# A change to a kernel

A Trainium2 kernel in raw Bass. Each change is traced through the code before it is run; then its result is given, and at the end why.

## The inputs

From the reference program:

~~~python
D_MODEL = 1024
BATCH = 1
SEQ = 4096
DEPTH = 1
DEC_BATCH = 8
DEC_SEQ = 16
PAST_LEN = 1024
CHUNK = 64
SSD_WIDTH = D_MODEL // 2
SSD_HEAD_DIM = 64
SSD_HEADS = SSD_WIDTH // SSD_HEAD_DIM
SSD_GROUPS = 2
SSD_HEADS_PER_GROUP = SSD_HEADS // SSD_GROUPS
SSD_STATE = 128
CONV_WIDTH = 4
CONV_DIM = SSD_WIDTH + 2 * SSD_GROUPS * SSD_STATE
GMLP_WIDTH = D_MODEL - SSD_WIDTH
GMLP_GROUPS = 8
GMLP_GROUP_DIM = GMLP_WIDTH // GMLP_GROUPS
GMLP_CHUNK = 128
IN_PROJ = SSD_WIDTH + CONV_DIM + SSD_HEADS + 2 * GMLP_WIDTH
N_EXPERT_GROUPS = 4
EXPERTS_PER_GROUP = 8
N_EXPERTS = N_EXPERT_GROUPS * EXPERTS_PER_GROUP
TOP_K_IN_GROUP = 2
D_EXPERT = 256
MOE_BLOCK = 128
EPS = 1e-6
kernel_name = "hybrid_ssd_gmlp_hmoe_stream_step"
~~~

The reference program's inputs, by name, type and shape:

~~~text
x_prompt: float32 [1, 4096, 1024]
x_sample: float32 [8, 16, 1024]
cache_conv: float32 [1, 8, 3, 1024]
state_ssm: float32 [1, 8, 8, 64, 128]
norm1_g: float32 [1, 1024]
w_in: float32 [1, 1024, 2568]
conv_w: float32 [1, 4, 1024]
conv_b: float32 [1, 1024]
dt_bias: float32 [1, 8]
a_log: float32 [1, 8]
d_skip: float32 [1, 8]
ssm_norm_g: float32 [1, 512]
ln_v_g: float32 [1, 512]
ln_v_b: float32 [1, 512]
w_spatial: float32 [1, 8, 128, 128]
b_spatial: float32 [1, 8, 128]
w_out: float32 [1, 1024, 1024]
norm2_g: float32 [1, 1024]
w_router_group: float32 [1, 1024, 4]
b_router_group: float32 [1, 4]
w_router_expert: float32 [1, 1024, 32]
b_router_expert: float32 [1, 32]
w_gate: float32 [1, 32, 1024, 256]
w_up: float32 [1, 32, 1024, 256]
w_down: float32 [1, 32, 256, 1024]
final_norm_g: float32 [1024]
~~~

## The kernel

This version passes the check below. Parts that the changes do not touch are left out, as marked.

~~~python
from contextlib import ExitStack
import concourse.bass as bass
from concourse import mybir
F32 = mybir.dt.float32
I32 = mybir.dt.int32
U32 = mybir.dt.uint32
ALU = mybir.AluOpType
ACT = mybir.ActivationFunctionType
AX = mybir.AxisListType
P = 128
D = 1024
KD = D // P
SEQ = 4096
NP = SEQ // P
NT = NP + 1
T = NT * P
SB, SL = 8, 16
H, HD = 8, 64
G, N = 2, 128
W = H * HD
CD = W + 2 * G * N
CB = CD // P
CW = 4
INP = W + CD + H + 2 * W
COL_Z, COL_X, COL_DT, COL_GU, COL_GV = 0, W, W + CD, W + CD + H, W + CD + H + W
NG, EG = 4, 8
NE = NG * EG
DE = 256
NR = NG + NE
R_G1, R_CBIAS, R_CW = 0, KD, KD + CB
R_BSP = R_CW + CW * CB
# ... lines 32 to 38 stand in the diff
BIG = 1e30
class Steps:
    def __init__(self, eng, sem, fence=lambda n, k: None):
        self.eng, self.sem, self.base, self.n, self.fence = eng, sem, 0, 0, fence
    def inc(self, ins):
        self.n += 1
        ins.then_inc(self.sem, 1)
# ... lines 46 to 52 left out
        self.before, self.per_turn = self.base + self.n, per_turn
# ... lines 54 to 58 left out
def after(eng, sem, n):
    if isinstance(n, int) and n <= 0:
        return
    eng.wait_ge(sem, n)
DVE_TURN, POOL_TURN = 102, 32
def build(nc, x_prompt, x_sample, cache_conv, state_ssm, norm1_g, w_in, conv_w, conv_b, dt_bias, a_log,
# ... lines 65 to 68 left out
    with ctx:
        def sb(name, shape, dt=F32):
            return ctx.enter_context(nc.sbuf_tensor(name, shape, dt))
        def ps(name, shape):
            return ctx.enter_context(nc.psum_tensor(name, shape, F32))
        def sem(name):
            return ctx.enter_context(nc.semaphore(name))
        x2_d = nc.dram_tensor("x2_rows", [T, D], F32).ap()
# ... lines 77 to 86 stand in the diff
        tri_s = sb("tri_s", [P, P])
        blk_s = sb("blk_s", [P, P])
# ... lines 89 to 94 left out
        g2_b = sb("g2_b", [P, D])
        lng_b = sb("lng_b", [P, W])
        lnb_b = sb("lnb_b", [P, W])
        small_b = sb("small_b", [P, 3 * H])
        dtb_b, alog_b, dsk_b = (small_b[:, k * H:(k + 1) * H] for k in range(3))
        aneg_b = sb("aneg_b", [P, H])
        rb_b = sb("rb_b", [P, NR])
        wr_sb = sb("wr_sb", [P, KD, NR])
        wsT = sb("wsT", [P, H, P])
        slot_zero = sb("slot_zero", [P, NE * T // P // 8], I32)
        cols = sb("cols", [P, NROW])
        x_in = [sb(f"x_in{u}", [P, D]) for u in range(2)]
# ... lines 107 to 110 left out
        xc = sb("xc", [P, CB, P])
# ... lines 112 to 115 left out
        gv = sb("gv", [P, W])
# ... lines 117 to 119 left out
        xw = sb("xw", [P, W])
        state = sb("state", [P, W])
        yb = sb("yb", [P, W])
        tmp = sb("tmp", [P, W])
# ... lines 124 to 126 left out
        rows = h2[0:NROW, 0:P]
# ... lines 128 to 153 left out
        tcol = sb("tcol", [P, 5])
# ... lines 155 to 158 left out
        PB = [ps(f"PB{u}", [P, 512]) for u in range(2)]
        TB = [ps(f"TB{u}", [P, 4, P]) for u in range(2)]
        SS = ps("SS", [P, 2, 512])
        YB = ps("YB", [P, 512])
        MB = ps("MB", [P, 512])
        dt_p, acs_p, tot_p = MB[:, 0:H], MB[:, H:2 * H], MB[:, 2 * H:3 * H]
# ... lines 165 to 167 left out
        names = """consts w_scaled eout_a cols_full cols_out ws_full ws_out
# ... lines 169 to 179 left out
            tab_cols tab_rows tab_half fenced tables gx_T gx_out0 gx_out1 gu_full silu_out hb_ready hbT_full hbT_out dn_full dn_out0 dn_out1
            fin_add fin_idx fin_sq fin_r fin_out""".split()
# ... lines 182 to 201 stand in the diff
        x2_tiles = x2_d.rearrange("(t p) d -> t p d", p=P)
# ... lines 203 to 213 left out
        def take(n):
            used[0] += n
            assert used[0] <= ARENA, used[0]
            return arena[:, used[0] - n:used[0]]
        CMW = SB * (P + SL)
        st_old = take(SB * W).rearrange("p (q b n) -> p q b n", q=SB, b=4)
        st_T = take(SB * W).rearrange("p (q w) -> p q w", q=SB)
        cmask = take(G * CMW).rearrange("p (g w) -> p g w", g=G)
        bmask = take(G * SB * N).rearrange("p (g q n) -> p g q n", g=G, q=SB)
        wsT_s = take(H * P).rearrange("p (h t) -> p h t", h=H)
        ws_nat = take(H * P).rearrange("p (h t) -> p h t", h=H)
        xT_s = take(CB * SB * (SL + CW - 1)).rearrange("p (b q l) -> p b q l", b=CB, q=SB)
        cache_sb = take(CD)
        adt_e = take(W)
# ... lines 228 to 234 stand in the diff
        FB = 4
        y_row = [[take(D) for _ in range(2)] for _ in range(FB)]
# ... lines 237 to 240 left out
        fidx = [take(2).bitcast(I32) for _ in range(FB)]
        wts = [take(2) for _ in range(FB)]
        def half(b):
            return slice(4 * b, 4 * b + 4)
        def flat(ap):
            return ap.rearrange("p a b -> p (a b)")
# ... lines 247 to 254 left out
        def over_tiles(eng, turn, steps=None, per_turn=0):
# ... lines 256 to 269 left out
        def transpose8(pe, src, waits, done):
            for b in range(2):
                for sm, n in waits(b):
                    after(pe, s[sm], n)
                for k in range(4):
                    mm = nc.tensor.transpose(TB[b][:, k, :], src(4 * b + k), ident[:])
                mm.then_inc(s[done], 1)
        def block_of(t):
            return lambda c: t[:, c * P:(c + 1) * P]
        def project(pe, u, out, col, n, done, waits):
            for sm, v in waits:
                pe.wait_ge(s[sm], v)
            for k in range(KD):
                mm = nc.tensor.matmul(out, hT[u][:, k, :], w_in_sb[:, k, col:col + n], start=k == 0, stop=k == KD - 1)
            mm.then_inc(s[done], 1)
        def pe_turn(pe, tn):
# ... lines 286 to 362 left out
            if tn.next2:
                pe.wait_ge(s["x_scaled"], i + 3)
# ... lines 365 to 368 left out
            transpose8(pe, block_of(ycat),
                       lambda b: [("xT_out", 2 * i + 5 + b) if tn.next2 else ("xb_out", 2 * i + 1 + b)], "ycT_full")
            if tn.next:
# ... lines 372 to 378 stand in the diff
                else:
                    pe.wait_ge(*((s["ycat_hi"], i + 1) if b == 0 else (s["x2_half"], 2 * i)))
# ... lines 381 to 384 left out
        def pe_router(pe, i):
            pe.wait_ge(s["h2T_out"], 2 * i)
            pe.wait_ge(*((s["rank_read"], NP) if isinstance(i, int) and i == NT else (s["cb_read"], i + 1)))
# ... lines 388 to 390 left out
        def pe_rank(pe, i, after_decay=False):
            pe.wait_ge(s["pick_ready"], i)
            if after_decay:
                pe.wait_ge(s["smp_dec_out"], 1)
# ... lines 395 to 410 stand in the diff
                    mm = nc.tensor.transpose(TB[q % 2][:, k, :], st_old[:, q, k, :], ident[:])
                mm.then_inc(s["smp_st_T"], 1)
        def pe_sample_states(pe):
            pe.wait_ge(s["smp_masks"], 3)
            pe.wait_ge(s["smp_st_out"], SB)
# ... lines 416 to 421 left out
            pe.wait_ge(s["lg_read"], NP)
# ... lines 423 to 432 stand in the diff
            pe_router(pe, NT)
            pe_rank(pe, NT)
            for k in range(4):
# ... lines 436 to 462 stand in the diff
            i, j, u = tn.i, tn.j, tn.u
# ... lines 464 to 469 left out
            for b in range(2):
                act.wait_ge(s["xbcT_full"], 2 * i + 1 + b)
                if tn.sample:
                    for k in range(4):
                        ins = nc.scalar.activation(xT_s[:, 4 * b + k, :, CW - 1:],
                                                   TB[b][:, k, :].rearrange("p (q l) -> p q l", q=SB), ACT.Copy)
                else:
                    act.wait_ge(s["halo_saved"], i + 1)
                    ins = nc.scalar.activation(xT[:, half(b), CW - 1:], TB[b][:, :, :], ACT.Copy)
# ... lines 479 to 553 left out
        def act_sample_setup(act):
            R = SB * (CW - 1)
            act.wait_ge(s["smp_cache_T"], 1)
            for b in range(2):
                for k in range(4):
                    ins = nc.scalar.activation(xT_s[:, 4 * b + k, :, 0:CW - 1],
                                               SS[:, b, k * R:(k + 1) * R].rearrange("p (q l) -> p q l", q=SB), ACT.Copy)
                ins.then_inc(s["smp_cache_out"], 1)
            for q in range(SB):
                act.wait_ge(s["smp_st_T"], q + 1)
                nc.scalar.activation(st_T[:, q, :], flat(TB[q % 2][:, :, :]), ACT.Copy).then_inc(s["smp_st_out"], 1)
        def act_end(act):
            act_x2sq(act, NP, NP // 2, NP % 2)
            act_h2T(act, NT)
            act.wait_ge(s["gexin_ready"], NT)
            nc.scalar.activation(gexo[:, :], gex[:, :], ACT.Exp).then_inc(s["gexout_ready"], 1)
# ... lines 570 to 577 stand in the diff
                act_xsq(act, 0, u)
                act_xT(act, u, u)
            act.wait_ge(s["proj0"], 1)
            nc.scalar.activation(xbc[:, 0:512], PB[0][:, :], ACT.Copy).then_inc(s["xbc0_out"], 1)
            act.wait_ge(s["proj1"], 1)
            nc.scalar.activation(xbc[:, 512:], PB[1][:, :], ACT.Copy).then_inc(s["xbc1_out"], 1)
            act.wait_ge(s["proj_gu"], 1)
# ... lines 585 to 590 stand in the diff
            nc.scalar.activation(zz[0][:, :], PB[1][:, :], ACT.Copy).then_inc(s["z_out"], 1)
            over_tiles(act, lambda tn: act_turn(act, tn))
        V = nc.vector
# ... lines 594 to 597 left out
        def dve_turn(dve, st, tn):
# ... lines 599 to 659 left out
            V.tensor_tensor(ycat[:, W:], tmp[:, :], gu[u][:, :], ALU.mult).then_inc(s["ycat_hi"], 1)
# ... lines 661 to 664 left out
            st.link(V.tensor_tensor(heads(tmp[:, :]), heads(SS[:, 0, :]), per_head(e_out[:, 0:H]), ALU.mult))
# ... lines 666 to 674 stand in the diff
            if tn.prev:
                dve_slots(dve, st, i)
            dve.wait_ge(s["yr_ready"], i + 1)
            for g in range(G):
                c = slice(g * 256, (g + 1) * 256)
                ins = V.tensor_scalar(ycat[:, c], yb[:, c], rs[:, 2 + g:3 + g], None, ALU.mult)
            ins.then_inc(s["ycat_ready"], 1)
# ... lines 682 to 688 left out
                V.tensor_tensor(x_res[u][:, c], x_res[u][:, c], PB[b][:, :], ALU.add).then_inc(s["x2_half"], 1)
# ... lines 690 to 698 left out
            V.tensor_scalar(x_in[u][:, :], x_in[u][:, :], rs[:, 0:1], None, ALU.mult).then_inc(s["x_scaled"], 1)
        def dve_v(dve, st, t):
            dve.wait_ge(s["gv_out"], t + 1)
            st.inc(V.bn_stats(bn6[:, :], gv[:, :]))
            st.wait()
            if not isinstance(t, int):
                V.memset(spare[:, 3:4], 0.0)
            V.bn_aggr(mv[:, :], bn6[:, :]).then_inc(s["bn_ready"], 1)
            dve.wait_ge(s["vr_ready"], t + 1)
            st.link(V.tensor_scalar(gv[:, :], gv[:, :], mv[:, 0:1], rs[:, 4:5], ALU.subtract, ALU.mult))
            st.link(V.tensor_tensor(gv[:, :], gv[:, :], lng_b[:, :], ALU.mult))
            V.tensor_tensor(gv[:, :], gv[:, :], lnb_b[:, :], ALU.add).then_inc(s["v_ready"], 1)
        def dve_dt(dve, st, t):
            dve.wait_ge(s["dt_done"], t + 1)
            V.tensor_tensor(dtw[:, 0, :], dt_p, dtb_b, ALU.add).then_inc(s["dt_read"], 1)
            dve.wait_ge(s["dt_read"], t + 1)
            V.scalar_tensor_tensor(out=dtw[:, 1, :], in0=dtw[:, 0, :], scalar=-1.0, in1=dtw[:, 0, :],
                                   op0=ALU.mult, op1=ALU.min).then_inc(s["dtneg_ready"], 1)
            dve.wait_ge(s["dtexp_ready"], t + 1)
            st.link(V.tensor_scalar(dtw[:, 3, :], dtw[:, 2, :], 2.0, None, ALU.add))
            V.reciprocal(dtw[:, 4, :], dtw[:, 3, :]).then_inc(s["dtrec_ready"], 1)
# ... lines 720 to 769 left out
        def dve_sample_masks(dve, st):
            dve.wait_ge(s["smp_zero"], 2)
            dve.wait_ge(s["xc_ready"], NT)
            for g in range(G):
                ins = V.tensor_copy(cmask[:, g, :].rearrange("p (q w) -> p q w", q=SB)[:, :, 0:SL],
                                    xc[:, 6 + g, :].rearrange("p (q l) -> p q l", q=SB))
            ins.then_inc(s["smp_masks"], 1)
            for g in range(G):
                ins = V.tensor_tensor(bmask[:, g, :, :],
                                      btok[:, g * N:(g + 1) * N].rearrange("p (a n) -> p a n", a=1).broadcast_to([P, SB, N]),
                                      row_s[:, :].rearrange("p (q a) -> p q a", a=1).broadcast_to([P, SB, N]), ALU.mult)
            ins.then_inc(s["smp_masks"], 1)
            V.tensor_copy(heads(adt_e), per_head(adt[:, :])).then_inc(s["smp_masks"], 1)
        def dve_sample_states(dve, st):
            dve.wait_ge(s["smp_dec_out"], 1)
            for n in range(8):
                b, w = n // 2, n % 2
                o = st_old[:, half(w), b, :]
# ... lines 788 to 794 stand in the diff
            st.inc(V.memset(carry[:, :], 0.0))
# ... lines 796 to 821 stand in the diff
            if not isinstance(n, int):
# ... lines 823 to 920 left out
        def sp_turn(sp, tn):
# ... lines 922 to 926 left out
            if tn.prev:
                sp.wait_ge(s["h2_ready"], i)
                sp.dma_start(at_tile(x2_tiles, i - 1), x_res[v][:, :]).then_inc(x2_stored, 16)
                sp.dma_start(at_tile(h2_tiles, i - 1), h2[:, :]).then_inc(h2_stored, 16)
# ... lines 931 to 933 left out
            if tn.next:
                sp.dma_start(at_tile(ys_tiles, 2 * T // P + i), at_tile(x_tiles, i)).then_inc(ys_filled, 16)
            if isinstance(i, int) and i == NP - 1:
# ... lines 937 to 988 stand in the diff
            sp.dma_start(x_in[0][:, :], input_tile(2)).then_inc(x_loaded[0], 16)
            sp.wait_ge(s["consts"], 1)
# ... lines 991 to 997 stand in the diff
        SURE = 2 * T // P // 2
        def entry(eng, row, at, low, high):
            return eng.value_load(tab[0:1, row, bass.ds(at, 1)], min_val=low, max_val=high)
        def pairs_used(eng):
# ... lines 1002 to 1010 stand in the diff
            return used
        def dve_tables(dve, st):
            nb, some, pend, pstart, nth = (eqt[:, :], em[:, :], oh[:, 0, :], oh[:, 1, :], oh[:, 2, :])
            ni = slots32[:, 0:NE]
            col = [rt[:, c:c + 1] for c in range(12)]
            block, ebase, kth, start, place, last = col[0:6]
# ... lines 1017 to 1036 left out
            st.link(V.tensor_scalar(place, place, float(T // P - 1), float(P), ALU.min, ALU.mult))
            st.inc(V.scalar_tensor_tensor(out=place, in0=ebase, scalar=float(T), in1=place, op0=ALU.mult, op1=ALU.add))
# ... lines 1039 to 1046 stand in the diff
            st.inc(V.tensor_scalar(last, tok0[:, :], 1.0, None, ALU.add))
            st.wait()
# ... lines 1049 to 1051 left out
            V.tensor_scalar(tcol[:, 4:5], start, 1.0, None, ALU.add).then_inc(s["tab_cols"], 1)
# ... lines 1053 to 1058 left out
            V.tensor_copy(pend_i[0:1, :], MB[0:1, 0:P]).then_inc(s["tables"], 1)
        def dve_rows_of_picks(dve, st):
            pstart = oh[:, 1, :]
            shape2 = [P, 2 * NT, NE]
            def over_t(x):
                return x.rearrange("p (a e) -> p a e", a=1).broadcast_to(shape2)
            pk = flat(pickk[:, :, :])
            st.link(V.tensor_copy(pickk[:, :, :], picks[:, :, 0:2]))
            st.link(V.tensor_tensor(pos_t, over_t(iota_e[:, :]), pk.rearrange("p (t a) -> p t a", a=1).broadcast_to(shape2), ALU.is_equal))
            st.link(V.tensor_tensor(pos_t, pos_t, over_t(pstart), ALU.mult))
            st.link(V.tensor_reduce(pk, pos_t, AX.X, ALU.add))
# ... lines 1070 to 1101 stand in the diff
            pool.wait_ge(h2_stored, 16 * NT)
            def gather(p):
                offs = [entry(pool, TAB_OFF, 2 * p + u, 0, NE * T - P) for u in range(2)]
                for u in range(2):
                    after(pool, gathered[u], 16 * p)
                    pool.dma_start(idx[u][:, :], slot_d[bass.ds(offs[u], P), :]).then_inc(idx_loaded[u], 16)
# ... lines 1108 to 1117 left out
        def pe_rows(pe, b, u, j):
            pe.wait_ge(gathered[u], 16 * (j + 1))
            for k in range(2):
                after(pe, s[f"gx_out{k}"], b)
                for c in range(4):
# ... lines 1123 to 1131 stand in the diff
            for k in range(KD):
                mm = nc.tensor.matmul(PB[u][:, :], hT[u][:, k, :], arena[:, bass.ds(slot + k * 2 * DE, 2 * DE)],
                                      start=k == 0, stop=k == KD - 1)
            mm.then_inc(s["gu_full"], 1)
        def pe_table_rows(pe):
            pe.wait_ge(s["tab_cols"], 1)
            pe.wait_ge(s["rank_read"], NT)
            for c in range(4):
                mm = nc.tensor.transpose(MB[0:1, c * P:(c + 1) * P], tcol[:, c:c + 1], ident[:])
            mm.then_inc(s["tab_rows"], 1)
            pe.wait_ge(s["tab_half"], 1)
# ... lines 1143 to 1148 stand in the diff
            pe.wait_ge(s["h2_ready"], NT)
            def pair(j):
                for u in range(2):
                    b = 2 * j + u
                    nj, nu = (j, 1) if u == 0 else (j + 1, 0)
                    pe_gate_up(pe, 2 * nj + nu, nu)
                    pe.wait_ge(s["hb_ready"], b + 1)
                    after(pe, s["hbT_out"], b)
                    for k in range(2):
# ... lines 1158 to 1164 stand in the diff
                        for k in range(2):
                            mm = nc.tensor.matmul(SS[:, n, :], hTb[:, k, :],
                                                  arena[:, bass.ds(slot + KD * 2 * DE + k * D + n * 512, 512)],
                                                  start=k == 0, stop=k == 1)
                    mm.then_inc(s["dn_full"], 1)
# ... lines 1170 to 1173 left out
        def act_phase2(act):
            act.wait_ge(x2_stored, 16 * NT)
            act.wait_ge(ys_filled, 16 * NP)
# ... lines 1177 to 1186 stand in the diff
                for u in range(2):
                    b = 2 * j + u
                    act.wait_ge(s["hbT_full"], b + 1)
                    after(act, s["dn_full"], b + 1)
                    nc.scalar.activation(hTb, YBv, ACT.Copy).then_inc(s["hbT_out"], 1)
                    silu(b + 1, 1 - u)
                    rows0(b + 2, u)
                    act.wait_ge(s["dn_full"], b + 2)
                    after(act, ys_stored[u], 16 * j)
                    nc.scalar.activation(x_res[u][:, 0:512], SS[:, 0, :], ACT.Copy).then_inc(s["dn_out0"], 1)
                    act.wait_ge(s["dn_out1"], b + 1)
                    act.wait_ge(s["dn_out0"], b + 1)
                    act.dma_start(at_tile(ys_tiles, b), x_res[u][:, :]).then_inc(ys_stored[u], 16)
            rows0(0, 0)
# ... lines 1201 to 1210 stand in the diff
                after(dve, s["hbT_full"], b - 1)
                V.tensor_tensor(hb2[u], silu_g[u], PB[u][:, DE:], ALU.mult).then_inc(s["hb_ready"], 1)
            def pair(j):
                for u in range(2):
                    b = 2 * j + u
                    gate(b + 1, 1 - u)
                    rows1(b + 2, u)
                    dve.wait_ge(s["dn_full"], b + 2)
                    after(dve, ys_stored[u], 16 * j)
                    V.tensor_copy(x_res[u][:, 512:], SS[:, 1, :]).then_inc(s["dn_out1"], 1)
            dve.wait_ge(x2_stored, 16 * NT)
            dve.wait_ge(s["tables"], 1)
# ... lines 1223 to 1228 stand in the diff
            for r in range(FB):
# ... lines 1230 to 1243 left out
        def sp_phase3(sp):
            whole(sp, pairs_used(sp))
            sp.dma_start(gf_b, final_norm_g.rearrange("(a n) -> a n", a=1).broadcast_to([P, D])).then_inc(gf_loaded, 16)
            def load(q, r):
                sp.dma_start(x_row[r], at_tile(x2_tiles, FB * q + r)).then_inc(fx_loaded[r], 16)
            for r in range(FB):
                load(0, r)
            def turn(q, r):
# ... lines 1252 to 1256 left out
                if not isinstance(q, int) or ahead(q, r, FB):
                    load(q + 1, r)
# ... lines 1259 to 1265 stand in the diff
            for u in range(2):
# ... lines 1267 to 1269 left out
            def gather(q, r):
                t = FB * q + r
                pool.wait_ge(s["fin_idx"], t + 1)
# ... lines 1273 to 1299 left out
        def dve_phase3(dve, used):
            def prepare(q, r):
# ... lines 1302 to 1313 stand in the diff
                                       op0=ALU.mult, op1=ALU.add).then_inc(fin_one, 1)
                if not (isinstance(t, int) and t == 0):
                    scale(*ahead(q - 1, r, FB - 1))
                dve.wait_ge(fin_one, t + 1)
# ... lines 1318 to 1322 left out
            def scale(q, r):
# ... lines 1324 to 1326 left out
                count = 2 * q + r // 2
# ... lines 1328 to 1337 left out
        def _(pe):
# ... lines 1339 to 1341 left out
        def _(act):
            act_phase1(act)
            act_phase3(act, act_phase2(act))
        @block.vector
# ... lines 1346 to 1353 stand in the diff
            pool_phase3(pool, pool_phase2(pool))
        @block.sync
        def _(sp):
# ... lines 1357 to 1380 left out
~~~

## The check

Each version is built for the chip and then run in the instruction-level simulator with its race detector on. The run must end, and the outputs must be finite and agree with the reference within bounds. A version can fail by a data race, a semaphore race, a deadlock, NaN or inf, wrong values, a read of memory that it has not written, or a refusal by the build. The simulator fills memory that was never written with NaN and refuses most reads of bytes that still belong to an earlier tile.

## Change 1, to the kernel above

~~~diff
--- before.py
+++ after.py
@@ -32,7 +32,9 @@
 R_SG = R_BSP + H
 R_BSS = R_SG + W // P
 NROW = R_BSS + H
-N_CONST = 5 + SB + 3 + 2 + 3 + 2
+N_ROWS = 6
+N_CONST = 3 + 2 + 3 + 2 + 1
+W_GROUPS = ((COL_X, 512), (COL_X + 512, 512 + H), (COL_GU, 512), (COL_GV, 512), (COL_Z, 512))
 NBLK = 2 * T // P + NE
 EPS = 1e-6
 ARTANH = (2.000000007681758, 0.6666632164140268, 0.40024595229739224, 0.27965157758356346, 0.28157778304302755)
@@ -77,10 +79,11 @@
         h2_d = nc.dram_tensor("h2_rows", [T, D], F32).ap()
         ys_d = nc.dram_tensor("expert_rows", [NBLK * P, D], F32).ap()
         slot_d = nc.dram_tensor("slot_tokens", [NE * T, 1], I32).ap()
-        ARENA = KD * INP
+        W_IN = KD * INP
+        ARENA = W_IN + KD * D
         arena = sb("arena", [P, ARENA])
-        w_in_sb = arena[:, :].rearrange("p (k n) -> p k n", k=KD)
-        w_out_sb = sb("w_out_sb", [P, KD, D])
+        w_in_sb = arena[:, 0:W_IN].rearrange("p (k n) -> p k n", k=KD)
+        w_out_sb = arena[:, W_IN:].rearrange("p (k n) -> p k n", k=KD)
         ident = sb("ident", [P, P])
         tri = sb("tri", [P, P])
         stri = sb("stri", [P, P])
@@ -182,20 +185,20 @@
         s = {n: sem(n) for n in names}
         x_loaded = [sem(f"x_loaded{u}") for u in range(2)]
         res_loaded = [sem(f"res_loaded{u}") for u in range(2)]
-        win_loaded = [sem(f"win_loaded{k}") for k in range(2)]
-        const_loaded, ws_loaded, wout_loaded = sem("const_loaded"), sem("ws_loaded"), sem("wout_loaded")
+        win_loaded = [sem(f"win_loaded{k}") for k in range(len(W_GROUPS))]
+        rows_loaded, const_loaded, wout_loaded = sem("rows_loaded"), sem("const_loaded"), sem("wout_loaded")
         slots_zeroed, scattered = sem("slots_zeroed"), sem("scattered")
         x2_stored, h2_stored = sem("x2_stored"), sem("h2_stored")
-        convp_stored, convs_stored, vs_stored, ssm_stored = (sem(n) for n in ("convp_stored", "convs_stored", "vs_stored", "ssm_stored"))
-        smp_cache_loaded, smp_st_loaded, smp_ws_loaded = sem("smp_cache_loaded"), sem("smp_st_loaded"), sem("smp_ws_loaded")
-        w_loaded, ys_filled = sem("w_loaded"), sem("ys_filled")
+        convp_stored, convs_stored, ssm_stored = (sem(n) for n in ("convp_stored", "convs_stored", "ssm_stored"))
+        smp_loaded = sem("smp_loaded")
+        w_loaded, wd_loaded, ys_filled = (sem(n) for n in ("w_loaded", "wd_loaded", "ys_filled"))
         idx_loaded = [sem(f"idx_loaded{u}") for u in range(2)]
         gathered = [sem(f"gathered{u}") for u in range(2)]
         ys_stored = [sem(f"ys_stored{u}") for u in range(2)]
         fx_loaded = [sem(f"fx_loaded{r}") for r in range(4)]
         fy_gathered = [sem(f"fy_gathered{r}") for r in range(4)]
         fy_stored = [sem(f"fy_stored{u}") for u in range(2)]
-        gf_loaded, fin_w, fin_one, pool_fin = (sem(n) for n in ("gf_loaded", "fin_w", "fin_one", "pool_fin"))
+        gf_loaded, fin_one, pool_fin = (sem(n) for n in ("gf_loaded", "fin_one", "pool_fin"))
         dve_step, pool_step = sem("dve_step"), sem("pool_step")
         x_tiles = x_prompt.rearrange("a (t p) d -> (a t) p d", p=P)
         y_tiles = y_prompt.rearrange("a (t p) d -> (a t) p d", p=P)
@@ -228,7 +231,9 @@
         st_dec = take(4 * SB)
         used[0] = 0
         WSLOT = KD * 2 * DE + 2 * D
-        SLOT = [take(WSLOT) for _ in range(2)]
+        SLOT_AT = [W_IN, 0]
+        SLOT = [arena[:, a:a + WSLOT] for a in SLOT_AT]
+        take(WSLOT)
         pickk = take(2 * NT).rearrange("p (t a) -> p t a", a=2)
         pos_t = take(2 * NT * NE).rearrange("p (t e) -> p t e", e=NE)
         used[0] = 0
@@ -372,7 +377,7 @@
                 project(pe, v, dt_p, COL_DT, H, "dt_done", [("cb_read", 1) if tn.first else ("rank_read", i)])
             pe.wait_ge(s["ycT_out"], 2 * (i + 1))
             if tn.first:
-                pe.wait_ge(s["w_scaled"], 2)
+                pe.wait_ge(s["w_scaled"], len(W_GROUPS) + 1)
             for b in range(2):
                 if tn.next:
                     pe.wait_ge(s[("gu_out", "z_out")[b]], i + 2)
@@ -395,16 +400,14 @@
             nc.tensor.matmul(rk_p, stri[:], oh[:, 2, :], start=True, stop=True)
             nc.tensor.matmul(cnt_p, ones[:], oh[:, 2, :], start=True, stop=True).then_inc(s["rank_done"], 1)
         def pe_sample_setup(pe):
-            pe.wait_ge(smp_cache_loaded, 16)
+            pe.wait_ge(smp_loaded, 16 * (SB + 2))
             pe.wait_ge(s["state_ready"], NP + 1)
             R = SB * (CW - 1)
             for c in range(CB):
                 mm = nc.tensor.transpose(SS[:, c // 4, (c % 4) * R:(c % 4 + 1) * R], cache_sb[0:R, c * P:(c + 1) * P],
                                          ident[0:R, 0:R])
             mm.then_inc(s["smp_cache_T"], 1)
-            pe.wait_ge(smp_ws_loaded, 16 * SB)
             transpose8(pe, lambda c: ws_nat[:, c, :], lambda b: [("ycT_out", 2 * NP - 1 + b)], "smp_ws_T")
-            pe.wait_ge(smp_st_loaded, 16)
             for q in range(SB):
                 pe.wait_ge(*((s["smp_ws_out"], q + 1) if q < 2 else (s["smp_st_out"], q - 1)))
                 for k in range(4):
@@ -423,10 +426,6 @@
             for b in range(4):
                 mm = nc.tensor.matmul(sd_p[:, b * SB:(b + 1) * SB], adt_e[:, b * P:(b + 1) * P], row_s[:], start=True, stop=True)
             mm.then_inc(s["smp_dec_full"], 1)
-            for n in range(8):
-                after(pe, s["smp_new"], n)
-                nc.tensor.matmul(SS[:, 1, :], xw[:, (n // 2) * P:(n // 2 + 1) * P],
-                                 flat(bmask[:, n // 4, half(n % 2), :]), start=True, stop=True).then_inc(s["states_done"], 1)
         def pe_end(pe, tn):
             pe.wait_ge(s["h2_ready"], NT)
             transpose8(pe, block_of(h2), lambda b: [("ycT_out", 2 * NT - 1 + b)], "h2T_full")
@@ -436,27 +435,28 @@
                 mm = nc.tensor.transpose(YB[:, k * P:(k + 1) * P], state[:, k * P:(k + 1) * P], ident[:])
                 if k == 0:
                     mm.then_inc(s["dn_full"], 1)
+                if k == 1:
+                    mm.then_inc(s["gu_full"], 1)
             mm.then_inc(s["stateT_full"], 1)
         def pe_phase1(pe):
             pe.wait_ge(s["consts"], 1)
             pe.wait_ge(s["x_scaled"], 1)
             transpose8(pe, block_of(x_in[0]), lambda b: [], "xT_full")
+            pe.wait_ge(rows_loaded, 16 * N_ROWS)
+            nc.tensor.transpose(MB[:, 0:NROW], rows[0:NROW, :], ident[0:NROW, 0:NROW]).then_inc(s["cols_full"], 1)
+            pe.wait_ge(s["x_scaled"], 2)
+            transpose8(pe, block_of(x_in[1]), lambda b: [("xT_out", 1 + b)], "xT_full")
+            project(pe, 0, PB[0][:, :], COL_X, 512, "proj0", [("xT_out", 2), ("w_scaled", 1)])
+            project(pe, 0, PB[1][:, :], COL_X + 512, 512, "proj1", [("w_scaled", 2)])
+            project(pe, 0, PB[0][:, :], COL_GU, 512, "proj_gu", [("xbc0_out", 1), ("w_scaled", 3)])
+            project(pe, 0, PB[1][:, :], COL_GV, 512, "proj_gv", [("xbc1_out", 1), ("w_scaled", 4)])
+            project(pe, 0, dt_p, COL_DT, H, "dt_done", [("cols_out", 1)])
+            project(pe, 0, PB[1][:, :], COL_Z, 512, "proj_z", [("gv_out", 1), ("w_scaled", 5)])
             pe.wait_ge(const_loaded, 16 * N_CONST)
-            nc.tensor.transpose(MB[:, 0:NROW], rows[0:NROW, :], ident[0:NROW, 0:NROW]).then_inc(s["cols_full"], 1)
-            pe.wait_ge(ws_loaded, 16)
             for b in range(2):
                 for k in range(4):
                     mm = nc.tensor.transpose(SS[:, b, k * P:(k + 1) * P], xc[:, 4 * b + k, :], ident[:])
             mm.then_inc(s["ws_full"], 1)
-            pe.wait_ge(s["x_scaled"], 2)
-            transpose8(pe, block_of(x_in[1]), lambda b: [("xT_out", 1 + b)], "xT_full")
-            pe.wait_ge(s["w_scaled"], 1)
-            project(pe, 0, PB[0][:, :], COL_X, 512, "proj0", [("xT_out", 2)])
-            project(pe, 0, PB[1][:, :], COL_X + 512, 512, "proj1", [])
-            project(pe, 0, PB[0][:, :], COL_GU, 512, "proj_gu", [("xbc0_out", 1)])
-            project(pe, 0, PB[1][:, :], COL_GV, 512, "proj_gv", [("xbc1_out", 1)])
-            project(pe, 0, dt_p, COL_DT, H, "dt_done", [("cols_out", 1)])
-            project(pe, 0, PB[1][:, :], COL_Z, 512, "proj_z", [("gv_out", 1)])
             pe.wait_ge(s["ws_out"], 2)
             over_tiles(pe, lambda tn: pe_turn(pe, tn))
         def act_turn(act, tn):
@@ -570,8 +570,6 @@
             act.wait_ge(s["stateT_full"], 1)
             nc.scalar.activation(tmp[:, :], YB[:, :], ACT.Copy).then_inc(s["stateT_out"], 1)
         def act_phase1(act):
-            act.wait_ge(const_loaded, 16 * N_CONST)
-            nc.scalar.activation(aneg_b[:, :], alog_b, ACT.Exp).then_inc(s["eout_a"], 1)
             for u in range(2):
                 if u == 1:
                     act.wait_ge(s["xr_ready"], 1)
@@ -585,6 +583,8 @@
             nc.scalar.activation(gu[0][:, :], PB[0][:, :], ACT.Gelu_apprx_tanh).then_inc(s["gu_out"], 1)
             act.wait_ge(s["proj_gv"], 1)
             nc.scalar.activation(gv[:, :], PB[1][:, :], ACT.Gelu_apprx_tanh).then_inc(s["gv_out"], 1)
+            act.wait_ge(const_loaded, 16 * N_CONST)
+            nc.scalar.activation(aneg_b[:, :], alog_b, ACT.Exp).then_inc(s["eout_a"], 1)
             act.wait_ge(s["dtneg_ready"], 1)
             nc.scalar.activation(dtw[:, 2, :], dtw[:, 1, :], ACT.Exp).then_inc(s["dtexp_ready"], 1)
             act.wait_ge(s["proj_z"], 1)
@@ -666,9 +666,7 @@
             st.link(V.tensor_tensor(yb[:, :], yb[:, :], tmp[:, :], ALU.add))
             dve.wait_ge(s["zs_ready"], i + 1)
             V.tensor_tensor(yb[:, :], yb[:, :], zz[u][:, :], ALU.mult).then_inc(s["gated_ready"], 1)
-            if tn.sample:
-                dve_sample_states(dve, st)
-            else:
+            if not tn.sample:
                 dve.wait_ge(s["states_done"], i + 1)
                 st.link(V.tensor_tensor(heads(state[:, :]), heads(state[:, :]), per_head(e_out[:, H:2 * H]), ALU.mult))
                 V.tensor_tensor(state[:, :], state[:, :], SS[:, 1, :], ALU.add).then_inc(s["state_ready"], 1)
@@ -788,7 +786,7 @@
                 d = st_dec[:, b * SB + 4 * w:b * SB + 4 * w + 4].rearrange("p (q a) -> p q a", a=1).broadcast_to([P, 4, N])
                 dve.wait_ge(s["states_done"], NP + 1 + n)
                 st.link(V.tensor_tensor(o, o, d, ALU.mult))
-                V.tensor_tensor(o, o, SS[:, 1, :].rearrange("p (q n) -> p q n", q=4), ALU.add).then_inc(s["smp_new"], 1)
+                V.tensor_tensor(o, o, SS[:, n % 2, :].rearrange("p (q n) -> p q n", q=4), ALU.add).then_inc(s["smp_new"], 1)
         def dve_phase1(dve):
             st = Steps(dve, dve_step)
             V.memset(xT[:, :, 0:CW - 1], 0.0).then_inc(s["halo_saved"], 1)
@@ -796,26 +794,26 @@
             V.memset(state[:, :], 0.0).then_inc(s["state_ready"], 1)
             dve_scale_x(dve, 0, 0)
             dve_scale_x(dve, 1, 1)
+            dve.wait_ge(s["cols_full"], 1)
+            V.tensor_copy(cols[:, :], MB[:, 0:NROW]).then_inc(s["cols_out"], 1)
+            dve.wait_ge(s["cols_out"], 1)
+            for g, (c, n) in enumerate(W_GROUPS):
+                dve.wait_ge(win_loaded[g], 16)
+                for k in range(KD):
+                    ins = V.tensor_scalar(w_in_sb[:, k, c:c + n], w_in_sb[:, k, c:c + n], cols[:, R_G1 + k:R_G1 + k + 1], None, ALU.mult)
+                ins.then_inc(s["w_scaled"], 1)
             dve.wait_ge(s["eout_a"], 1)
             st.link(V.tensor_scalar(aneg_b[:, :], aneg_b[:, :], -1.0, None, ALU.mult))
-            dve.wait_ge(s["cols_full"], 1)
-            V.tensor_copy(cols[:, :], MB[:, 0:NROW]).then_inc(s["cols_out"], 1)
+            dve_dt(dve, st, 0)
+            dve_v(dve, st, 0)
             dve.wait_ge(s["ws_full"], 1)
             for b in range(2):
                 V.tensor_tensor(wsT[:, half(b), :], SS[:, b, :].rearrange("p (h t) -> p h t", h=4), over(tri, 4),
                                 ALU.mult).then_inc(s["ws_out"], 1)
-            dve.wait_ge(s["cols_out"], 1)
-            for k in range(KD):
-                if k % 4 == 0:
-                    dve.wait_ge(win_loaded[k // 4], 16)
-                ins = V.tensor_scalar(w_in_sb[:, k, :], w_in_sb[:, k, :], cols[:, R_G1 + k:R_G1 + k + 1], None, ALU.mult)
-            ins.then_inc(s["w_scaled"], 1)
             dve.wait_ge(wout_loaded, 16)
             for k in range(W // P):
                 ins = V.tensor_scalar(w_out_sb[:, k, :], w_out_sb[:, k, :], cols[:, R_SG + k:R_SG + k + 1], None, ALU.mult)
             ins.then_inc(s["w_scaled"], 1)
-            dve_dt(dve, st, 0)
-            dve_v(dve, st, 0)
             over_tiles(dve, lambda tn: dve_turn(dve, st, tn), st, DVE_TURN)
             return st
         def fence(n, k):
@@ -937,52 +935,53 @@
                 sp.wait_ge(s["xbc1_out"], NP)
                 sp.dma_start(conv_prompt[0, 0, :, :], xbc[P - CW + 1:, :]).then_inc(convp_stored, 16)
                 sp.wait_ge(s["dt_done"], NT)
-                sp.dma_start(cache_sb[0:SB * (CW - 1), :], cache_conv.rearrange("a q l c -> (a q l) c")).then_inc(smp_cache_loaded, 16)
-                sp.dma_start(st_old, state_ssm.rearrange("a q (b h) d n -> (h d) (a q) b n", b=4)).then_inc(smp_st_loaded, 16)
+                sp.dma_start(cache_sb[0:SB * (CW - 1), :], cache_conv.rearrange("a q l c -> (a q l) c")).then_inc(smp_loaded, 16)
+                sp.dma_start(st_old, state_ssm.rearrange("a q (b h) d n -> (h d) (a q) b n", b=4)).then_inc(smp_loaded, 16)
                 sp.wait_ge(s["smp_zero"], 1)
                 for q in range(SB):
                     c = slice(q * SL, (q + 1) * SL)
-                    sp.dma_start(ws_nat[c, :, c], w_spatial[0, :, 0:SL, 0:SL].rearrange("h t s -> t h s")).then_inc(smp_ws_loaded, 16)
+                    sp.dma_start(ws_nat[c, :, c], w_spatial[0, :, 0:SL, 0:SL].rearrange("h t s -> t h s")).then_inc(smp_loaded, 16)
             if tn.sample:
                 sp.wait_ge(s["xbc1_out"], NT)
                 for k in range(CW - 1):
                     sp.dma_start(conv_sample[0, :, k, :], xbc[SL - CW + 1 + k::SL, :]).then_inc(convs_stored, 16)
                 sp.wait_ge(s["v_ready"], NT)
-                sp.dma_start(gmlp_v_sample.rearrange("a q l c -> (a q l) c"), gv[:, :]).then_inc(vs_stored, 16)
-            if tn.end:
-                sp.wait_ge(s["smp_new"], 8)
-                sp.dma_start(ssm_sample.rearrange("a q (b h) d n -> (h d) (a q) b n", b=4), st_old).then_inc(ssm_stored, 16)
-                sp.wait_ge(s["stateT_out"], 1)
-                sp.dma_start(ssm_prompt.rearrange("a q (b h) d n -> (h d) (a q b) n", b=4),
-                             tmp[:, :].rearrange("p (b n) -> p b n", b=4)).then_inc(ssm_stored, 16)
+                sp.dma_start(gmlp_v_sample.rearrange("a q l c -> (a q l) c"), gv[:, :]).then_inc(convs_stored, 16)
+        def store_states(sp):
+            sp.wait_ge(s["smp_new"], 8)
+            sp.dma_start(ssm_sample.rearrange("a q (b h) d n -> (h d) (a q) b n", b=4), st_old).then_inc(ssm_stored, 16)
+            sp.wait_ge(s["stateT_out"], 1)
+            sp.dma_start(ssm_prompt.rearrange("a q (b h) d n -> (h d) (a q b) n", b=4),
+                         tmp[:, :].rearrange("p (b n) -> p b n", b=4)).then_inc(ssm_stored, 16)
         def sp_phase1(sp):
             for u in range(2):
                 sp.dma_start(x_in[u][:, :], input_tile(u)).then_inc(x_loaded[u], 16)
-            def row(dst, src):
-                sp.dma_start(dst, src).then_inc(const_loaded, 16)
-                count[0] += 1
-            count = [0]
-            row(rows[R_G1:R_G1 + KD, :], norm1_g.rearrange("a (k p) -> (a k) p", p=P))
-            row(rows[R_CBIAS:R_CBIAS + CB, :], conv_b.rearrange("a (k p) -> (a k) p", p=P))
-            row(rows[R_CW:R_BSP, :], conv_w.rearrange("a w (k p) -> (a w k) p", p=P))
-            row(rows[R_BSP:R_SG, :], b_spatial[0, :, :])
-            row(rows[R_SG:R_BSS, :], ssm_norm_g.rearrange("a (k p) -> (a k) p", p=P))
-            for q in range(SB):
-                row(rows[R_BSS:NROW, q * SL:(q + 1) * SL], b_spatial[0, :, 0:SL])
-            for k, w in enumerate((dt_bias, a_log, d_skip)):
-                row(small_b[:, k * H:(k + 1) * H], w.broadcast_to([P, H]))
-            row(rb_b[:, 0:NG], b_rg.broadcast_to([P, NG]))
-            row(rb_b[:, NG:], b_re.broadcast_to([P, NE]))
-            row(g2_b[:, :], norm2_g.broadcast_to([P, D]))
-            row(lng_b[:, :], ln_v_g.broadcast_to([P, W]))
-            row(lnb_b[:, :], ln_v_b.broadcast_to([P, W]))
-            row(wr_sb[:, :, 0:NG], w_rg[0, :, :].rearrange("(k p) n -> p k n", p=P))
-            row(wr_sb[:, :, NG:], w_re[0, :, :].rearrange("(k p) n -> p k n", p=P))
-            assert count[0] == N_CONST, count
-            sp.dma_start(xc[:, :, :], w_spatial[0, :, :, :].rearrange("h t s -> t h s")).then_inc(ws_loaded, 16)
+            def small(dst, src, loaded=const_loaded):
+                sp.dma_start(dst, src).then_inc(loaded, 16)
+                count[loaded] += 1
+            count = {rows_loaded: 0, const_loaded: 0}
+            small(rows[R_G1:R_G1 + KD, :], norm1_g.rearrange("a (k p) -> (a k) p", p=P), rows_loaded)
+            small(rows[R_CBIAS:R_CBIAS + CB, :], conv_b.rearrange("a (k p) -> (a k) p", p=P), rows_loaded)
+            small(rows[R_CW:R_BSP, :], conv_w.rearrange("a w (k p) -> (a w k) p", p=P), rows_loaded)
+            small(rows[R_BSP:R_SG, :], b_spatial[0, :, :], rows_loaded)
+            small(rows[R_SG:R_BSS, :], ssm_norm_g.rearrange("a (k p) -> (a k) p", p=P), rows_loaded)
+            small(rows[R_BSS:NROW, :].rearrange("h (q l) -> h q l", q=SB),
+                  b_spatial[0, :, 0:SL].rearrange("h (a l) -> h a l", a=1).broadcast_to([H, SB, SL]), rows_loaded)
             w_rows = w_in[0, :, :].rearrange("(k p) n -> p k n", p=P)
-            for k in range(2):
-                sp.dma_start(w_in_sb[:, half(k), :], w_rows[:, half(k), :]).then_inc(win_loaded[k], 16)
+            for k, (c, n) in enumerate(W_GROUPS):
+                sp.dma_start(w_in_sb[:, :, c:c + n], w_rows[:, :, c:c + n]).then_inc(win_loaded[k], 16)
+                if k == 0:
+                    for q, w in enumerate((dt_bias, a_log, d_skip)):
+                        small(small_b[:, q * H:(q + 1) * H], w.broadcast_to([P, H]))
+                    small(rb_b[:, 0:NG], b_rg.broadcast_to([P, NG]))
+                    small(rb_b[:, NG:], b_re.broadcast_to([P, NE]))
+                    small(g2_b[:, :], norm2_g.broadcast_to([P, D]))
+                    small(lng_b[:, :], ln_v_g.broadcast_to([P, W]))
+                    small(lnb_b[:, :], ln_v_b.broadcast_to([P, W]))
+                    small(wr_sb[:, :, 0:NG], w_rg[0, :, :].rearrange("(k p) n -> p k n", p=P))
+                    small(wr_sb[:, :, NG:], w_re[0, :, :].rearrange("(k p) n -> p k n", p=P))
+            small(xc[:, :, :], w_spatial[0, :, :, :].rearrange("h t s -> t h s"))
+            assert (count[rows_loaded], count[const_loaded]) == (N_ROWS, N_CONST), count
             sp.dma_start(x_res[0][:, :], input_tile(0)).then_inc(res_loaded[0], 16)
             sp.dma_start(w_out_sb[:, :, :], w_out[0, :, :].rearrange("(k p) n -> p k n", p=P)).then_inc(wout_loaded, 16)
             sp.wait_ge(s["xT_full"], 2)
@@ -991,7 +990,7 @@
             for k in range(8):
                 sp.dma_start(slot_d.rearrange("(c p n) a -> c p (n a)", c=8, p=P)[k, :, :], slot_zero[:, :]).then_inc(slots_zeroed, 16)
             over_tiles(sp, lambda tn: sp_turn(sp, tn))
-        TAB_OFF, TAB_SLOT, TAB_WAIT = 0, 1, 2
+        TAB_OFF, TAB_SLOT, TAB_NTH = 0, 1, 2
         hTb = xdt[:, 0:2 * P].rearrange("p (k t) -> p k t", k=2)
         silu_g = [ycat[:, 0:DE], ycat[:, DE:2 * DE]]
         YBv = YB[:, 0:2 * P].rearrange("p (k t) -> p k t", k=2)
@@ -1002,9 +1001,11 @@
             return eng.value_load(misc[0:1, 0:1], min_val=SURE, max_val=NBLK // 2)
         def over_pairs(eng, pair):
             used = pairs_used(eng)
+            assert SURE % 2
             pair(0)
-            with eng.Fori(1, SURE) as j:
-                pair(j)
+            with eng.Fori(0, (SURE - 1) // 2) as m:
+                pair(2 * m + 1)
+                pair(2 * m + 2)
             with eng.Fori(SURE, NBLK // 2) as j:
                 with eng.If(j < used):
                     pair(j)
@@ -1039,8 +1040,8 @@
             st.link(V.tensor_copy(ni[:, 0:1], kth))
             st.link(V.tensor_scalar(ni[:, 0:1], ni[:, 0:1], 1, None, ALU.bitwise_and))
             st.inc(V.tensor_scalar(tcol[:, 0:1], place, float(NE * T), None, ALU.add))
-            st.inc(V.tensor_scalar(tcol[:, 1:2], ni[:, 0:1], float(WSLOT), None, ALU.mult))
-            st.inc(V.tensor_scalar(tcol[:, 2:3], kth, 1.0, 48.0, ALU.add, ALU.mult))
+            st.inc(V.tensor_scalar(tcol[:, 1:2], ni[:, 0:1], float(SLOT_AT[1] - SLOT_AT[0]), float(SLOT_AT[0]), ALU.mult, ALU.add))
+            st.inc(V.tensor_scalar(tcol[:, 2:3], kth, 1.0, None, ALU.add))
             st.link(V.tensor_scalar(cmp, nth, tok0[:, :], None, ALU.is_le))
             st.link(V.tensor_reduce(start, cmp, AX.X, ALU.add))
             st.link(V.tensor_scalar(tcol[:, 3:4], start, float(NE - 1), None, ALU.min))
@@ -1070,32 +1071,40 @@
             st.link(V.scalar_tensor_tensor(out=rowpos[:, :, :], in0=pickk[:, :, :], scalar=float(P), in1=picks[:, :, 2:4],
                                            op0=ALU.mult, op1=ALU.add))
         def sp_phase2(sp):
-            def load(e, slot):
-                w = SLOT[slot]
-                gup = w[:, 0:KD * 2 * DE].rearrange("p (k n) -> p k n", k=KD)
-                dn = w[:, KD * 2 * DE:].rearrange("p (k n) -> p k n", k=2)
-                def of(x):
-                    return x[0, e, :, :] if isinstance(e, int) else x[0, bass.ds(e, 1), :, :].rearrange("a k n -> (a k) n")
-                sp.dma_start(gup[:, :, 0:DE], of(w_gate).rearrange("(k p) n -> p k n", p=P)).then_inc(w_loaded, 16)
-                sp.dma_start(gup[:, :, DE:], of(w_up).rearrange("(k p) n -> p k n", p=P)).then_inc(w_loaded, 16)
-                sp.dma_start(dn, of(w_down).rearrange("(k p) n -> p k n", p=P)).then_inc(w_loaded, 16)
+            def of(x, e):
+                return x[0, e, :, :] if isinstance(e, int) else x[0, bass.ds(e, 1), :, :].rearrange("a k n -> (a k) n")
+            def load_gate_up(e, slot):
+                gup = SLOT[slot][:, 0:KD * 2 * DE].rearrange("p (k n) -> p k n", k=KD)
+                sp.dma_start(gup[:, :, 0:DE], of(w_gate, e).rearrange("(k p) n -> p k n", p=P)).then_inc(w_loaded, 16)
+                sp.dma_start(gup[:, :, DE:], of(w_up, e).rearrange("(k p) n -> p k n", p=P)).then_inc(w_loaded, 16)
+            def load_down(e, slot):
+                dn = SLOT[slot][:, KD * 2 * DE:].rearrange("p (k n) -> p k n", k=2)
+                sp.dma_start(dn, of(w_down, e).rearrange("(k p) n -> p k n", p=P)).then_inc(wd_loaded, 16)
+            sp.wait_ge(s["x2_half"], 2 * NT)
+            load_gate_up(0, 0)
+            load_down(0, 0)
+            store_states(sp)
+            sp.wait_ge(s["tables"], 1)
+            sp.wait_ge(w_loaded, 32)
+            sp.wait_ge(wd_loaded, 16)
             sp.wait_ge(ssm_stored, 32)
-            sp.wait_ge(s["smp_new"], 8)
-            load(0, 0)
-            sp.wait_ge(s["tables"], 1)
-            sp.wait_ge(w_loaded, 48)
             experts = sp.value_load(misc[0:1, 1:2], min_val=1, max_val=NE)
             with sp.If(1 < experts):
-                load(entry(sp, 3, 1, 0, NE - 1), 1)
+                second = entry(sp, 3, 1, 0, NE - 1)
+                load_gate_up(second, 1)
+                load_down(second, 1)
             with sp.Fori(1, NE // 2) as m:
                 for c in range(2):
                     k = 2 * m + c
                     with sp.If(k < experts):
                         expert = entry(sp, 3, k, 0, NE - 1)
                         before = sp.value_load(pend_i[0:1, bass.ds(k - 2, 1)], min_val=1, max_val=NBLK + 1)
-                        sp.wait_ge(w_loaded, 48 * k)
+                        sp.wait_ge(w_loaded, 32 * k)
+                        sp.wait_ge(s["gu_full"], before)
+                        load_gate_up(expert, c)
+                        sp.wait_ge(wd_loaded, 16 * k)
                         sp.wait_ge(s["dn_full"], before)
-                        load(expert, c)
+                        load_down(expert, c)
         def pool_phase2(pool):
             pool.wait_ge(s["tables"], 1)
             pool.wait_ge(scattered, 32 * NT)
@@ -1123,9 +1132,8 @@
                     mm = nc.tensor.transpose(TB[k][:, c, :], x_in[u][:, (4 * k + c) * P:(4 * k + c + 1) * P], ident[:])
                 mm.then_inc(s["gx_T"], 1)
         def pe_gate_up(pe, b, u):
-            slot = entry(pe, TAB_SLOT, b, 0, WSLOT)
-            ready = entry(pe, TAB_WAIT, b, 48, 48 * NE)
-            pe.wait_ge(w_loaded, ready)
+            slot = entry(pe, TAB_SLOT, b, 0, W_IN)
+            pe.wait_ge(w_loaded, entry(pe, TAB_NTH, b, 1, NE) * 32)
             for k in range(2):
                 pe.wait_ge(s[f"gx_out{k}"], b + 1)
             after(pe, s["hb_ready"], b - 1)
@@ -1143,6 +1151,11 @@
             nc.tensor.transpose(MB[0:1, 0:P], tcol[:, 4:5], ident[:]).then_inc(s["tab_rows"], 1)
         def pe_phase2(pe):
             pe_table_rows(pe)
+            pe.wait_ge(s["smp_masks"], 3)
+            for n in range(8):
+                after(pe, s["smp_new"], n - 1)
+                nc.tensor.matmul(SS[:, n % 2, :], xw[:, (n // 2) * P:(n // 2 + 1) * P],
+                                 flat(bmask[:, n // 4, half(n % 2), :]), start=True, stop=True).then_inc(s["states_done"], 1)
             pe.wait_ge(s["stateT_out"], 1)
             pe.wait_ge(s["tables"], 1)
             pe.wait_ge(s["h2T_out"], 2 * NT)
@@ -1158,7 +1171,8 @@
                         mm = nc.tensor.transpose(YBv[:, k, :], hb2[u][:, k * P:(k + 1) * P], ident[:])
                     mm.then_inc(s["hbT_full"], 1)
                     pe_rows(pe, b + 2, u, j + 1)
-                    slot = entry(pe, TAB_SLOT, b, 0, WSLOT)
+                    slot = entry(pe, TAB_SLOT, b, 0, W_IN)
+                    pe.wait_ge(wd_loaded, entry(pe, TAB_NTH, b, 1, NE) * 16)
                     pe.wait_ge(s["hbT_out"], b + 1)
                     for n in range(2):
                         after(pe, s[f"dn_out{n}"], b)
@@ -1177,10 +1191,10 @@
             act.wait_ge(s["tables"], 1)
             def rows0(b, u):
                 act.wait_ge(s["gx_T"], 2 * b + 1)
-                after(act, s["gu_full"], b - 1)
+                after(act, s["gu_full"], b)
                 nc.scalar.activation(hT[u][:, half(0), :], TB[0][:, :, :], ACT.Copy).then_inc(s["gx_out0"], 1)
             def silu(b, u):
-                act.wait_ge(s["gu_full"], b + 1)
+                act.wait_ge(s["gu_full"], b + 2)
                 after(act, s["hb_ready"], b - 1)
                 nc.scalar.activation(silu_g[u], PB[u][:, 0:DE], ACT.Silu).then_inc(s["silu_out"], 1)
             def pair(j):
@@ -1201,10 +1215,10 @@
             rows0(1, 1)
             silu(0, 0)
             return over_pairs(act, pair)
-        def dve_phase2(dve):
+        def dve_phase2(dve, st):
             def rows1(b, u):
                 dve.wait_ge(s["gx_T"], 2 * b + 2)
-                after(dve, s["gu_full"], b - 1)
+                after(dve, s["gu_full"], b)
                 V.tensor_copy(hT[u][:, half(1), :], TB[1][:, :, :]).then_inc(s["gx_out1"], 1)
             def gate(b, u):
                 dve.wait_ge(s["silu_out"], b + 1)
@@ -1223,6 +1237,7 @@
             rows1(0, 0)
             rows1(1, 1)
             gate(0, 0)
+            dve_rows_of_picks(dve, st)
             return over_pairs(dve, pair)
         LAST = NP // FB
         def over_out(eng, turn):
@@ -1259,7 +1274,7 @@
             over_out(sp, turn)
             for u in range(2):
                 sp.wait_ge(fy_stored[u], 16 * (NP // 2 + 1 - u))
-            for sm, n in ((convp_stored, 1), (convs_stored, CW - 1), (vs_stored, 1), (ssm_stored, 2), (x2_stored, NT), (h2_stored, NT)):
+            for sm, n in ((convp_stored, 1), (convs_stored, CW), (ssm_stored, 2), (x2_stored, NT), (h2_stored, NT)):
                 sp.wait_ge(sm, 16 * n)
         def pool_phase3(pool, used):
             whole(pool, used)
@@ -1302,12 +1317,12 @@
                 t = FB * q + r
                 known = isinstance(t, int)
                 src = rowpos[:, t, :] if known else rowpos[:, bass.ds(t, 1), :].rearrange("p a c -> p (a c)")
-                V.tensor_copy(fidx[r], src).then_inc(s["fin_idx"], 1)
+                V.tensor_copy(fidx[r], src)
                 w = picks[:, t, 4:6] if known else picks[:, bass.ds(t, 1), 4:6].rearrange("p a c -> p (a c)")
-                V.tensor_copy(wts[r], w).then_inc(fin_w, 1)
+                V.tensor_copy(wts[r], w).then_inc(s["fin_idx"], 1)
             def turn(q, r):
                 t = FB * q + r
-                dve.wait_ge(fin_w, t + 1)
+                dve.wait_ge(s["fin_idx"], t + 1)
                 dve.wait_ge(fx_loaded[r], 16 * (q + 1))
                 dve.wait_ge(fy_gathered[r], 32 * (q + 1))
                 V.scalar_tensor_tensor(out=x_row[r], in0=y_row[r][0], scalar=wts[r][:, 0:1], in1=x_row[r],
@@ -1346,8 +1361,8 @@
         def _(dve):
             st = dve_phase1(dve)
             dve_tables(dve, st)
-            dve_rows_of_picks(dve, st)
-            dve_phase3(dve, dve_phase2(dve))
+            dve_sample_states(dve, st)
+            dve_phase3(dve, dve_phase2(dve, st))
         @block.gpsimd
         def _(pool):
             st = pool_phase1(pool)
~~~

### Trace

1. Hunks in order.
- Constants: `N_ROWS`, `N_CONST`, `W_GROUPS`.
- `w_out_sb` moves into the arena at `W_IN`.
- Semaphores are merged or split: `smp_loaded`, `wd_loaded`, `rows_loaded`, five `win_loaded`; `fin_w` goes.
- `SLOT_AT = [W_IN, 0]`.
- `w_scaled` wait becomes 6.
- PE sample setup has one wait; the eight state matmuls move to `pe_phase2`, alternating SS banks.
- `pe_end` adds a `gu_full` increment.
- PE, ACT and DVE prologues are reordered.
- SP: small loads reordered, `store_states` moved into phase 2, gate/up and down loads split.
- `over_pairs` unrolled by two; `TAB_SLOT` and `TAB_NTH` recomputed.
- `gu_full` waits shift by one; `dve_rows_of_picks` moves; final waits and `fin_idx` change.

2. Arena sizes. INP = 512+1024+8+1024 = 2568, so W_IN = 20544 and ARENA = 28736 floats. The separate 8192-float `w_out_sb` is gone, so the total does not grow. WSLOT = 4096+2048 = 6144: slot 0 spans 20544..26688 and slot 1 spans 0..6144. The largest down read starts at 20544+4096+1024+512 and ends at 26688. Sample buffers: st_old 0..4096, st_T ..8192, cmask ..10496, bmask ..12544, wsT_s and ws_nat ..14592, xT_s ..15808, cache_sb ..16832, adt_e ..17344, below W_IN through that point. The new pickk and pos_t occupy 6144..8322. In range.

3. Could load 0 overwrite `w_out_sb` still in use? SP waits `x2_half` 2*NT; each tile gives two increments, from the DVE add that reads the PB product, so the last w_out matmul has completed. Slot 1 covers st_old and half of st_T: SP waits `ssm_stored` 32 and `tables`. PE's st_T matmuls precede `pe_table_rows`, which feeds `tables`. Both overlaps are ordered.

4. Column groups: 512..1024, 1024..1544, 1544..2056, 2056..2568, 0..512. They cover all 2568 columns, the dt columns 1536..1544 being in group 2. Projections wait `w_scaled` 1, 2, 3, 4; dt follows with 2 already met; z waits 5; w_out makes 6 = len+1. Each `win_loaded[g]` has one DMA and a wait of 16.

5. Counts. `rows_loaded`: six calls, wait 96. `const_loaded`: 3+2+3+2 and xc = 11 = N_CONST. `smp_loaded`: cache, st_old and eight ws = 10, wait 160. `convs_stored`: 3+1 = CW. These four waits on shared semaphores take the full total; the Trainium skill's DMA page says that only the full count means the data has landed. The b_spatial broadcast is a repeated source with destination [8,8,16], legal.

6. Does the prologue cycle? DVE: scale x, `cols_full`, five scalings, `eout_a`, dt, v, `ws_full`. ACT reaches `eout_a` after gu and gv, which need w_scaled 3 and 4, already issued by DVE. PE issues dt before z, so `dt_done` comes, DVE gives `dtneg_ready`, ACT gives `dtexp_ready`. PE then needs `gv_out`, w_scaled 5 and const loads, and produces `ws_full`; DVE produces `ws_out`. `vr_ready` is not among ACT's printed prologue lines and its producer is unprinted; its needs cannot be traced further. No printed cycle. dtb_b, lng_b and the others are read by DVE after `eout_a`, which follows ACT's const wait. xc is safe because PE enters the turns only after `ws_out` 2.

7. State matmuls. PE waits `smp_masks` 3, then n=0 and n=1 need nothing, n=2 waits smp_new 1, n=7 waits 6. n=2 reuses bank 0 after piece 0 was read; n=7 reuses bank 1 after piece 5. Are the first two safe against earlier SS reads? PE waited `tab_cols`, issued by DVE after the whole sample turn. DVE waits NP+1+n, and states_done is NP after the prompt tiles. SS[:,0] and SS[:,1] are separate 2 KiB banks, so a write beside a read does not collide. First down matmul over pieces 6 and 7: PE waits `hb_ready` 1, which DVE issues after `dve_sample_states`. Closed by that wait.

8. Is xw still intact? It is read later than before. Writers of xw and aliases such as `cmp` or `hb2` are in left-out lines. hb2 is written by DVE only after states_done NP+8, so that one is harmless anyway. bmask at 10496..12544 lies outside slot 1 and pos_t.

9. SP and PE across the move: `store_states` waits smp_new 8 and stateT_out 1. DVE needs `tables` work, PE's matmuls follow `pe_table_rows`, and ACT's stateT copy follows `pe_end`. SP's x2 and h2 stores lie in its earlier turns. Nothing printed waits on SP past this point before smp_new 8.

10. gu_full offset. One increment in `pe_end` makes gate/up of block b count b+2. `silu(b)` waits b+2; `rows0(b)` and `rows1(b)` wait b, meaning block b-2 done, right for two hT buffers. SP waits `before`, which is last block count plus one, as for dn_full with its own extra increment in the same place. Correct on both semaphores.

11. Weight loads. Load 0 then waits 32 and 16; load 1; for k=2 SP waits w 64, gu_full, loads gate/up, waits wd 32, dn_full, loads down. No two generations are in flight on a semaphore, so PE's 32*nth and 16*nth cannot be met early. Could SP's dn_full wait block PE? Expert k+1's gate/up needs dn_full for expert k-2, whose down matmuls precede in PE order. At the last k the same holds. tcol column 1: parity 0 gives 20544, parity 1 gives -20544+20544 = 0, exact in fp32.

12. `over_pairs`: SURE = 33, odd. pair(0), then m=0 gives 1 and 2, m=7 gives 15 and 16, m=15 gives 31 and 32; the conditional loop begins at 33. More `value_load` results exist per loop body; a register limit is not stated by the Trainium skill.

13. `dve_rows_of_picks` now follows gate(0,0), still before phase 3 reads rowpos, and its pickk/pos_t avoid slot 1. `fin_idx` is put on the second copy: the skill calls the VectorE queue strict FIFO, with the pipe emptied after every op, so the later completion covers fidx. DVE waits it too before reading wts.

14. Weighing: no printed line gives a fault. The riskiest new access is the slot 0 load over `w_out_sb`, closed by `sp.wait_ge(s["x2_half"], 2 * NT)`; next is SS reuse, closed by `after(pe, s["smp_new"], n - 1)` and `hb_ready`. Remaining doubt lies in xw aliases and registers. The forecast is a pass.

Verdict before the run: it passes the check (chance of passing: 79 in 100).

### Result

The version passed the check.

## Why change 1 passed

A near version failed with a data race:

~~~text
RaceCondition: Single-core race (core 0)
READ(xc) without proper synchronization with prior op WRITE(xc) that updates const_loaded to 176, but this READ only waited on const_loaded >= 160. The prior op is SDMA packets on HWDGE queue of SP (qSPDynamicHW) engines 0,1,2,3,4,5,6,7,8,9,10,11,12,13,14,15 (#23 on engine 0).
Prior Instruction I-7896 :  SP DMACopy out=[dt.float32@xc_set:[[1024, 128], [128, 8], [1, 128]]] in=[dt.float32@in_w_spatial_set:[[128, 128], [16384, 8], [1, 128]]] queue=qSPDynamicHW mode=Copy oob_is_err=True cce_op=AluOpType.bypass single_packet=False ant_dge_precooked=True  update:S[const_loaded]+=16
[cut]
~~~

From that version to this one:

~~~diff
--- before.py
+++ after.py
@@ -453,4 +453,5 @@
             project(pe, 0, dt_p, COL_DT, H, "dt_done", [("cols_out", 1)])
             project(pe, 0, PB[1][:, :], COL_Z, 512, "proj_z", [("gv_out", 1), ("w_scaled", 5)])
+            pe.wait_ge(const_loaded, 16 * N_CONST)
             for b in range(2):
                 for k in range(4):
~~~

The easiest place to break was the spatial-weight load into `xc`. This change moves it from `ws_loaded` to the shared `const_loaded`, issued by `small(xc[:, :, :], ...)` after the last `w_in` group. It is the 11th const load, so it brings the count to 176 (`N_CONST = 3 + 2 + 3 + 2 + 1`).

PE transposes `xc` right after the z projection. The line that keeps this right is PE's `pe.wait_ge(const_loaded, 16 * N_CONST)`. The other waits do not cover the load. `("gv_out", 1)` is incremented by ACT before ACT's own const wait, and `("w_scaled", 5)` follows the `x` scaling, the row loads (through `cols_full`), the `w_in` loads and the scaling, none of which waits on `const_loaded`.

The near version differs by that one line. Its message names READ(xc) against the SP DMA into `xc_set` that takes `const_loaded` to 176, with only 160 covered, which is the ten earlier loads. No printed PE wait asks for 160. Likely the checker credits it through the last `w_in` load, issued on the same queue after those ten.

The deciding rule, for a load behind which no later DMA of its queue has been waited for, is in the message and in the DMA skill page: data has landed only once the completion semaphore shows that DMA's full count.

The trace in hindsight. The forecast was right. Steps 5 and 6 decided it: step 5 counts 11 and step 6 lists "const loads" among PE's needs. Neither tests the `xc` read against its load; step 6's "xc is safe because PE enters the turns only after `ws_out` 2" concerns later overwriting.

Step 1, "PE sample setup has one wait", is false: `state_ready` NP + 1 and the `smp_ws_out`/`smp_st_out` waits stay; three load waits became one.

Step 13, "pipe emptied after every op, so the later completion covers fidx": the VectorE page calls that gap "not a data-visibility fence", so the drain is the wrong ground. The conclusion itself stands on the in-order queue, as with the base kernel's single `ins.then_inc(s["ycat_ready"], 1)` after a loop of two ops, and the simulator accepted it.

Steps 3, 6, 8 and 9 rested partly on left-out lines. The pass settles the `xw` alias and register doubts for the check's build and simulator; the chip was not run.

To carry over. When a load is moved onto a shared DMA semaphore and its reader is reordered, check that the reader's own engine waits for the total including that load, or for another engine's increment made after such a wait, since other waits met through other engines may precede it.
